# A change to a kernel

A Trainium2 kernel in raw Bass. Each change is traced through the code before it is run; then its result is given, and at the end why.

## The inputs

From the reference program:

~~~python
D_MODEL = 1024
BATCH = 1
SEQ = 512
DEPTH = 2
F32 = jnp.float32
NORM_EPS = 1e-6
ROPE_THETA = 10000.0
HEAD_DIM = 64
ATTN_BLOCK = 128
A_HEADS = 8
A_KV_HEADS = 2
IDX_HEADS = 8
IDX_DIM = 64
A_TOPK_MAX = 256
B_WIDTH = 512
B_GROUP = 16
B_GROUPS = B_WIDTH // B_GROUP
B_STATE = 64
C_HEADS = 8
C_KV_HEADS = 2
CMP_LEN = 32
CMP_STRIDE = 16
CMP_HIDDEN = 256
SLC_LEN = 64
SLC_TOPN = 16
WIN = 512
C_BLOCK = 64
FORCE_SCORE = 1e9
D_HEADS = 4
D_KDIM = 64
D_VDIM = 128
GATE_RANK = 16
GATE_TAU = 16.0
GLA_CHUNK = 32
PEER_HEADS = 8
PEER_KEYS = 128
PEER_EXPERTS = PEER_KEYS * PEER_KEYS
PEER_QDIM = 256
PEER_TOPK = 16
PEER_BLOCK = 128
MIX_WIDTH = A_HEADS * HEAD_DIM + B_WIDTH
EVEN_COLS = (A_HEADS * HEAD_DIM, A_KV_HEADS * HEAD_DIM, A_KV_HEADS * HEAD_DIM,
             IDX_HEADS * IDX_DIM, IDX_DIM, IDX_HEADS, B_WIDTH)
kernel_name = 'hybrid_dsa_s5_nsa_gla_peer'
~~~

The reference program's inputs, by name, type and shape:

~~~text
x: float32 [1, 512, 1024]
l0_mix_norm: float32 [1024]
l0_w_in: float32 [1024, 1864]
l0_a_q_gain: float32 [64]
l0_a_k_gain: float32 [64]
l0_s5_log_dt: float32 [32]
l0_s5_a_re: float32 [32, 64]
l0_s5_a_im: float32 [32, 64]
l0_s5_b_re: float32 [32, 64, 16]
l0_s5_b_im: float32 [32, 64, 16]
l0_s5_c_re: float32 [32, 16, 64]
l0_s5_c_im: float32 [32, 16, 64]
l0_s5_d: float32 [32, 16]
l0_s5_w_glu: float32 [512, 512]
l0_s5_b_glu: float32 [512]
l0_w_out: float32 [1024, 1024]
l0_ffn_norm: float32 [1024]
l0_peer_wq: float32 [1024, 2048]
l0_peer_subkeys: float32 [8, 2, 128, 128]
l0_peer_u: float32 [16384, 1024]
l0_peer_v: float32 [16384, 1024]
l1_mix_norm: float32 [1024]
l1_w_in: float32 [1024, 2856]
l1_c_q_gain: float32 [64]
l1_c_k_gain: float32 [64]
l1_nsa_cmp_pos: float32 [32, 64]
l1_nsa_k_w1: float32 [2048, 256]
l1_nsa_k_w2: float32 [256, 64]
l1_nsa_v_w1: float32 [2048, 256]
l1_nsa_v_w2: float32 [256, 64]
l1_gla_w_gate: float32 [16, 256]
l1_gla_b_gate: float32 [256]
l1_gla_o_gain: float32 [128]
l1_w_out: float32 [1024, 1024]
l1_ffn_norm: float32 [1024]
l1_peer_wq: float32 [1024, 2048]
l1_peer_subkeys: float32 [8, 2, 128, 128]
l1_peer_u: float32 [16384, 1024]
l1_peer_v: float32 [16384, 1024]
~~~

## The kernel

This version passes the check below. Parts that the changes do not touch are left out, as marked.

~~~python
from contextlib import ExitStack
import numpy as np
import concourse.bass as bass
from concourse import mybir
F32 = mybir.dt.float32
F32R = mybir.dt.float32r
U32 = mybir.dt.uint32
ALU = mybir.AluOpType
ACT = mybir.ActivationFunctionType
AX = mybir.AxisListType
ds = bass.ds
P = 128
D = 1024
KD = D // P
SEQ = 512
NT = SEQ // P
HD = 64
# ... lines 18 to 20 left out
TAKEN = -3e38
LEAD = 1
S5_G, S5_C, S5_P = 32, 16, 64
S5_L = 8
S5_NC = SEQ // S5_L
S5_GP = S5_G // 2
WIDTH_B = S5_G * S5_C
L0_COLS = dict(q=(0, 512), k=(512, 128), v=(640, 128), iq=(768, 512), ik=(1280, 64), iw=(1344, 8), u=(1352, 512))
# ... lines 29 to 31 left out
L0_WIDTH = 1352
L1_WIDTH = 2856
TOPK_ATT = 128
CMP_LEN, CMP_STRIDE, CMP_HID = 32, 16, 256
NCMP = (SEQ - CMP_LEN) // CMP_STRIDE + 1
GLA_H, GLA_K, GLA_V, GLA_C = 4, 64, 128, 32
GLA_N = SEQ // GLA_C
PEER_H, PEER_K, PEER_TOP = 8, 128, 16
NLIST = 2 * PEER_H
PART_T = 64
# ... lines 42 to 54 stand in the diff
        return [self.stack.enter_context(self.nc.psum_tensor(f"{self.tag}_{name}{i}", [P, 512], F32))
                for i in range(n)]
    def sem(self, name):
        Tiles.opened.append(self.nc.alloc_semaphore(f"{self.tag}_{name}"))
        return Tiles.opened[-1]
    def sems(self, name, n):
# ... lines 61 to 72 stand in the diff
    Tiles.opened.clear()
    nc.all_engine_barrier()
class Chain:
    def __init__(self, eng, sem):
        self.eng, self.sem, self.n, self.off = eng, sem, 0, 0
    def put(self, ins):
        self.n += 1
        ins.then_inc(self.sem, 1)
    def link(self, ins):
        self.put(ins)
# ... lines 83 to 88 left out
class Consts:
    def __init__(self, nc, t, tables):
        self.loaded = t.stack.enter_context(nc.semaphore("constants_loaded"))
        self.n = 16 * len(tables)
        self.tile, self.src = {}, tables
        for name, ap in tables.items():
            self.tile[name] = t.sb(name, list(ap.shape))
# ... lines 96 to 108 left out
def load_all(nc, t, c, x_in, x):
    x_loaded = t.sem("x_loaded")
    with nc.Block() as block:
        @block.sync
        def _(sp):
            sp.dma_start(x[:], x_in.rearrange("(t p) d -> p t d", p=P)).then_inc(x_loaded, 16)
            for name, ap in c.src.items():
                sp.dma_start(c[name][:], ap).then_inc(c.loaded, 16)
            sp.wait_ge(x_loaded, 16)
            sp.wait_ge(c.loaded, c.n)
# ... lines 119 to 125 left out
def normed_transpose(nc, c, tag, x, gain_dram, hT):
    with Tiles(nc, tag) as t:
# ... lines 128 to 130 left out
        bank = t.banks("turned", 4)
        gain_in, ms_ready, root_ready = t.sem("gain_in"), t.sem("ms_ready"), t.sem("root_ready")
        dve, turned, taken, normed = t.sem("dve"), t.sem("turned"), t.sems("taken", 4), t.sem("normed")
        high = t.sem("high")
        block = t.block()
        @block.sync
        def _(sp):
            sp.dma_start(gain[:], gain_dram.partition_broadcast(P)).then_inc(gain_in, 16)
        @block.vector
        def _(v):
# ... lines 141 to 151 left out
            for k in range(KD):
                v.wait_ge(high, k + 1)
                v.tensor_tensor(hT[1][:, k, :], bank[k % 4][:], hT[0][:, k, :].bitcast(F32),
                                ALU.subtract).then_inc(taken[k % 4], 1)
        @block.scalar
        def _(act):
            act.wait_ge(ms_ready, 1)
            act.activation(root[:], ms[:], ACT.Sqrt).then_inc(root_ready, 1)
            for k in range(KD):
                act.wait_ge(turned, k + 1)
                act.copy(hT[0][:, k, :], bank[k % 4][:]).then_inc(high, 1)
        @block.tensor
        def _(pe):
            c.there(pe)
            pe.wait_ge(normed, NT)
            for k in range(KD):
                if k >= 4:
                    pe.wait_ge(taken[k % 4], k // 4)
# ... lines 170 to 181 stand in the diff
        w_in, high, low = t.sems("w_in", 2), t.sems("high", 2), t.leads("low", 2)
        ready, taken = t.leads("ready", 2), t.leads("taken", 2)
        block = t.block()
        @block.sync
        def _(sp):
            with sp.Fori(0, trips) as i:
                for s in range(2):
                    sp.wait_ge(low[s], LEAD + i)
                    sp.dma_start(raw[s][:], w_view[:, :, ds((i * 2 + s) * step, step)]).then_inc(w_in[s], 16)
        @block.scalar
        def _(act):
            with act.Fori(0, trips) as i:
                for s in range(2):
                    act.wait_ge(w_in[s], i * 16 + 16)
                    act.wait_ge(ready[s], LEAD + i * NT)
                    act.copy(halves[s][0][:], raw[s][:]).then_inc(high[s], 1)
        @block.gpsimd
        def _(pool):
            with pool.Fori(0, trips) as i:
                for s in range(2):
                    pool.wait_ge(high[s], i + 1)
                    pool.tensor_tensor(halves[s][1][:], raw[s][:], halves[s][0][:].bitcast(F32),
                                       ALU.subtract).then_inc(low[s], 1)
        @block.tensor
        def _(pe):
            with pe.Fori(0, trips) as i:
                for s in range(2):
                    pe.wait_ge(low[s], LEAD + i + 1)
                    pe.wait_ge(taken[s], LEAD + i * NT)
                    for m in range(NT):
                        for k in range(kk):
                            mm = passes(pe, bank[s * 4 + m][:, 0:step], [h[:, k, m * P:(m + 1) * P] for h in lhsT],
                                        [h[:, k, :] for h in halves[s]], k == 0, k == kk - 1)
                        mm.then_inc(ready[s], 1)
        @block.vector
        def _(v):
            with v.Fori(0, trips) as i:
                for s in range(2):
                    for m in range(NT):
                        out = dst[:, m, ds((i * 2 + s) * step, step)]
                        v.wait_ge(ready[s], LEAD + i * NT + m + 1)
                        if add:
                            ins = v.tensor_tensor(out, bank[s * 4 + m][:, 0:step], out, ALU.add)
# ... lines 225 to 232 stand in the diff
        ms, root, r = [t.sb(n, [rows, nt, widest]) for n in ("ms", "root", "r")]
        gains = [g for _, g in jobs if g is not None]
        gain = t.sb("gain", [rows, max(len(gains), 1), HD])
        dve, ms_ready, root_ready, gain_in = t.sem("dve"), t.sem("ms_ready"), t.sem("root_ready"), t.sem("gain_in")
        block = t.block()
        @block.sync
        def _(sp):
            for n, g in enumerate(gains):
                sp.dma_start(gain[:, n, :], g.partition_broadcast(rows)).then_inc(gain_in, 16)
        @block.vector
        def _(v):
            ch = Chain(v, dve)
            n = 0
            for a, g in jobs:
# ... lines 247 to 260 left out
                cs, sn = [bc(m, 2, heads) for m in (cos, sin)]
# ... lines 262 to 267 left out
                ch.put(v.tensor_tensor(x1, a1, a2, ALU.subtract))
                ch.link(v.tensor_tensor(x2, b1, b2, ALU.add))
        @block.scalar
        def _(act):
            n = 0
            for a, g in jobs:
                if g is not None:
                    few = slice(0, a.shape[2])
                    n += 1
                    act.wait_ge(ms_ready, n)
                    act.activation(root[:, :, few], ms[:, :, few], ACT.Sqrt).then_inc(root_ready, 1)
def turn(nc, c, tag, blocks, zero=()):
    with Tiles(nc, tag) as t:
        bank = t.banks("turned", 4)
        turned, taken, high = t.sem("turned"), t.sems("taken", 4), t.sem("high")
        block = t.block()
        split = isinstance(blocks[0][0], tuple)
        @block.tensor
        def _(pe):
            c.there(pe)
            for n, (dst, srcs, rows) in enumerate(blocks):
                if n >= 4:
                    pe.wait_ge(taken[n % 4], n // 4)
# ... lines 291 to 300 left out
        def _(pool):
            for z in zero:
                pool.memset(z, 0.0)
        @block.vector
        def _(v):
            for n, (dst, _, _) in enumerate(blocks):
                if split:
                    v.wait_ge(high, n + 1)
                    v.tensor_tensor(dst[1], turned_block(n), dst[0].bitcast(F32),
                                    ALU.subtract).then_inc(taken[n % 4], 1)
                elif n % 2 == 0:
                    v.wait_ge(turned, n + 1)
                    v.tensor_copy(dst, turned_block(n)).then_inc(taken[n % 4], 1)
        @block.scalar
        def _(act):
            for n, (dst, _, _) in enumerate(blocks):
                if split:
                    act.wait_ge(turned, n + 1)
                    act.copy(dst[0], turned_block(n)).then_inc(high, 1)
                elif n % 2 == 1:
                    act.wait_ge(turned, n + 1)
                    act.copy(dst, turned_block(n)).then_inc(taken[n % 4], 1)
def index_scores(nc, c, tag, iq, iw, ikT, score):
    with Tiles(nc, tag) as t:
# ... lines 325 to 328 left out
        bank = t.banks("s", NT - 1)
        q_staged, q_turned, q_there = t.sem("q_staged"), t.lead("q_turned"), t.sem("q_there")
        s_ready, rel_ready, rel_used, cleared = t.lead("s_ready"), t.lead("rel_ready"), t.lead("rel_used"), t.sem("clr")
        block = t.block()
        M = NT - 1
        @block.gpsimd
        def _(pool):
            pool.memset(score[:], 0.0).then_inc(cleared, 1)
            pool.memset(staged[:], 0.0).then_inc(cleared, 1)
            pool.wait_ge(cleared, 2)
            with pool.Fori(0, NH) as h:
                pool.wait_ge(q_turned, LEAD + h)
                pool.tensor_copy(staged[:, :, 0:HD], iq[:, :, ds(h * HD, HD)]).then_inc(q_staged, 1)
# ... lines 342 to 356 left out
        def _(act):
            with act.Fori(0, NH) as h:
                act.wait_ge(q_turned, LEAD + h + 1)
                act.wait_ge(s_ready, LEAD + h * M)
                act.copy(qT[:], bank_q[:]).then_inc(q_there, 1)
                for m in range(1, NT):
                    act.wait_ge(s_ready, LEAD + h * M + m)
                    act.wait_ge(rel_used, LEAD + h * M)
                    act.activation(rel[m - 1][:], bank[m - 1][:, 0:(m + 1) * P], ACT.Relu,
                                   scale=HD ** -0.5).then_inc(rel_ready, 1)
        @block.vector
        def _(v):
            v.wait_ge(cleared, 2)
            with v.Fori(0, NH) as h:
                for m in range(1, NT):
                    s = score[:, m, 0:(m + 1) * P]
                    v.wait_ge(rel_ready, LEAD + h * M + m)
                    v.wait_ge(rel_used, LEAD + h * M)
                    v.scalar_tensor_tensor(out=s, in0=rel[m - 1][:], scalar=iw[:, m, ds(h, 1)], in1=s,
                                           op0=ALU.mult, op1=ALU.add).then_inc(rel_used, 1)
# ... lines 377 to 380 left out
        block = t.block()
# ... lines 382 to 408 left out
        block = t.block()
        @block.vector
        def _(v):
            ch = Chain(v, dve)
            c.there(v)
            ch.link(v.memset(bias[:], 0.0))
            for m in range(NT):
                ch.link(v.tensor_copy(bias[:, m, m * P:(m + 1) * P], c["causal"][:]))
def attention(nc, c, tag, qT, kT, vals, bias, out, gate=None, add=False):
    with Tiles(nc, tag) as t:
# ... lines 419 to 428 left out
        block = t.block()
# ... lines 430 to 437 left out
        def _(pe):
# ... lines 439 to 456 left out
            def step(r, g, then):
# ... lines 458 to 471 left out
            trips(pe, step)
        @block.scalar
        def _(act):
            def place(r, g):
                act.wait_ge(s_ready, (r * 2 + g + 1) * NT)
                act.copy(q[g][:], qT[:, ds(r + g * TRIPS, 1), :].rearrange("p a n -> p (a n)")).then_inc(q_there, 1)
            def step(r, g, then):
# ... lines 479 to 485 left out
            trips(act, step)
        @block.vector
        def _(v):
# ... lines 489 to 499 left out
            def output(r, g, m):
                o = out[:, m, ds((r + g * TRIPS) * HD, HD)]
                v.wait_ge(o_ready, (r * 2 + g) * NT + m + 1)
                if add:
                    ins = v.scalar_tensor_tensor(out=o, in0=bank_o[m % 2][:, 0:HD], scalar=rden[:, m:m + 1],
                                                 in1=o, op0=ALU.mult, op1=ALU.add)
                else:
                    ins = v.tensor_scalar(o, bank_o[m % 2][:, 0:HD], rden[:, m:m + 1], None, ALU.mult)
                ins.then_inc(o_taken[m % 2], 1)
            def step(r, g, then):
# ... lines 510 to 527 left out
                output(r, g, NT - 1)
            for m in range(NT):
                add_bias(0, 0, m)
            per = 2 if gate is None else 3
            with v.Fori(0, TRIPS - 1) as r:
                ch.enter(r, 2 * per)
                step(r, 0, (r, 1))
                step(r, 1, (r + 1, 0))
# ... lines 536 to 546 stand in the diff
        bank = t.banks("out", 4)
        bank_t = t.banks("t", 4)
        w_in, high, low = t.sems("w_in", 2), t.sem("high"), t.sem("low")
        ready, taken, turned = t.sem("ready"), t.sem("taken"), t.sem("turned")
        early_moved, moved = t.sem("early_moved"), t.sem("moved")
        block = t.block()
        @block.sync
        def _(sp):
            for s in range(2):
                sp.dma_start(raw[s][:], w_view[:, :, s * STEP:(s + 1) * STEP]).then_inc(w_in[s], 16)
        @block.gpsimd
        def _(pool):
            for s in range(2):
                pool.wait_ge(high, s + 1)
                pool.tensor_tensor(halves[s][1][:], raw[s][:], halves[s][0][:].bitcast(F32),
                                   ALU.subtract).then_inc(low, 1)
        @block.tensor
        def _(pe):
            for s in range(2):
                pe.wait_ge(low, s + 1)
                if s:
                    pe.wait_ge(taken, PAIRS)
                for l in range(PAIRS):
                    for k in range(KD):
                        mm = passes(pe, bank[l][:, 0:STEP],
                                    [h[:, k, l:SEQ:PAIRS] for h in hT],
                                    [h[:, k, :] for h in halves[s]], k == 0, k == KD - 1)
                    mm.then_inc(ready, 1)
            c.there(pe)
            pe.wait_ge(taken, 2 * PAIRS)
            for g in range(S5_G):
                b = g // 4 % 4
                if g % 4 == 0 and g >= 16:
                    pe.wait_ge(moved, g // 4 - 3)
                mm = pe.transpose(bank_t[b][0:64, (g % 4) * P:(g % 4 + 1) * P],
                                  u_sb[:, g, :, :].rearrange("p l c -> p (l c)"), c["ident"][:])
                if g % 4 == 3:
                    mm.then_inc(turned, 1)
        @block.scalar
        def _(act):
# ... lines 587 to 609 stand in the diff
            t.sb(n, [P, S5_GP]) for n in ("dt", "dlr", "mag", "th", "nn", "red", "half", "sin_t", "sin_h", "cos_t",
# ... lines 611 to 617 stand in the diff
        every = {**raw, **raw3}
        @block.sync
        def _(sp):
            for n, tile in every.items():
                sp.dma_start(tile[:], ins[n]).then_inc(loaded, 16)
        @block.scalar
        def _(act):
            act.wait_ge(loaded, 16 * len(every))
            act.activation(dt[:], raw["log_dt"][:], ACT.Exp).then_inc(act_out, 1)
            act.wait_ge(act_in, 1)
            act.activation(mag[:], dlr[:], ACT.Exp).then_inc(act_out, 1)
            act.wait_ge(act_in, 2)
            act.activation(sin_t[:], red[:], ACT.Sin).then_inc(act_out, 1)
            act.activation(sin_h[:], half[:], ACT.Sin).then_inc(act_out, 1)
        @block.vector
        def _(v):
            ch = Chain(v, dve)
            def tt(out, a, b, op):
                ch.link(v.tensor_tensor(out, a, b, op))
# ... lines 637 to 640 left out
            tt(th[:], dt[:], li, ALU.mult)
# ... lines 642 to 655 left out
            tt(cos_t[:], sin_h[:], sin_h[:], ALU.mult)
# ... lines 657 to 662 left out
            for l in range(2, S5_L + 1):
# ... lines 664 to 667 left out
                ch.put(v.tensor_tensor(pr[:, :, l], u1[:], u2[:], ALU.subtract))
                ch.link(v.tensor_tensor(pi[:, :, l], fr[:], fi[:], ALU.add))
            tt(u1[:], lr, lr, ALU.mult)
            tt(u2[:], li, li, ALU.mult)
            tt(den[:], u1[:], u2[:], ALU.add)
            ch.link(v.reciprocal(den[:], den[:]))
            ch.link(v.tensor_scalar(nn[:], ar, -1.0, None, ALU.add))
            tt(u1[:], nn[:], lr, ALU.mult)
            tt(u2[:], ai, li, ALU.mult)
            tt(fr[:], u1[:], u2[:], ALU.add)
            tt(fr[:], fr[:], den[:], ALU.mult)
            tt(u1[:], ai, lr, ALU.mult)
            tt(u2[:], nn[:], li, ALU.mult)
            tt(fi[:], u1[:], u2[:], ALU.subtract)
            tt(fi[:], fi[:], den[:], ALU.mult)
            br, bi = raw3["b_re"][:], raw3["b_im"][:]
            frb, fib = bc(fr[:], 2, S5_C), bc(fi[:], 2, S5_C)
            tt(bb[:, 0], frb, br, ALU.mult)
            tt(t3[:], fib, bi, ALU.mult)
            tt(bb[:, 0], bb[:, 0], t3[:], ALU.subtract)
            tt(bb[:, 1], frb, bi, ALU.mult)
            tt(t3[:], fib, br, ALU.mult)
            tt(bb[:, 1], bb[:, 1], t3[:], ALU.add)
            for n, part in enumerate((cos_t, sin_t, mag)):
                ch.put(v.tensor_copy(step[:, n, :], part[:]))
            for l in range(S5_L):
                ch.put(v.tensor_copy(qr[:, :, l], pr[:, :, S5_L - 1 - l]))
                ch.put(v.tensor_copy(qi[:, :, l], pi[:, :, S5_L - 1 - l]))
            v.wait_ge(dve, ch.n)
            sh = [P, S5_GP, S5_L, S5_C]
            qrb, qib = bc(qr[:], 3, S5_C), bc(qi[:], 3, S5_C)
            bbr, bbi = bc(bb[:, 0], 2, S5_L), bc(bb[:, 1], 2, S5_L)
            tl = tmp[:, :, 0:S5_L, :]
            tt(vr[:], qrb, bbr, ALU.mult)
            tt(tl, qib, bbi, ALU.mult)
            tt(vr[:], vr[:], tl, ALU.subtract)
            tt(vi[:], qrb, bbi, ALU.mult)
            tt(tl, qib, bbr, ALU.mult)
            tt(vi[:], vi[:], tl, ALU.add)
# ... lines 707 to 717 stand in the diff
    with Tiles(nc, tag) as t:
        toep = t.sb("toep", [P, S5_G, LC])
        prod = t.sb("prod", [P, 4, S5_GP, S5_NC])
        kern = prod[0:S5_C].rearrange("p a g m -> p (a g m)").rearrange("p (g n) -> p g n", n=LC)
        skip, dd = t.sb("skip", [S5_C, S5_G]), t.sb("dd", [S5_C, S5_G, S5_C])
        xs = t.sb("xs", [P, 2, S5_GP, S5_NC])
        st = t.sb("st", [P, 2, S5_GP, S5_NC + 1])
        rot, pw = t.sb("rot", [P, 2, S5_GP, S5_NC]), t.sb("pw", [P, 2, S5_GP, 7])
        rho, decay = t.sb("rho", [P, S5_GP, 1]), t.sb("decay", [P, S5_GP, S5_NC])
        zs = t.sb("zs", [P, 2, S5_GP, S5_NC])
        u1, u2 = t.sb("u1", [P, S5_GP, 1]), t.sb("u2", [P, S5_GP, 1])
        bank = t.banks("b", 8)
# ... lines 730 to 732 left out
        block = t.block()
        @block.gpsimd
        def _(pool):
            pool.memset(toep[:], 0.0).then_inc(cleared, 1)
        @block.sync
        def _(sp):
            sp.dma_start(skip[:], ins["d_skip"]).then_inc(skip_in, 16)
            sp.wait_ge(cleared, 1)
            sp.wait_ge(k_there, 1)
            for l in range(S5_L):
                sp.dma_start(toep[l * S5_C:(l + 1) * S5_C, :, l * S5_C:LC],
                             kern[:, :, 0:LC - l * S5_C]).then_inc(toep_in, 16)
        @block.tensor
        def _(pe):
            for g in range(S5_G):
                lo, gp = 64 * (g % 2), g // 2
                out = bank[4 * (g % 2) + gp // 4][0:S5_C, (gp % 4) * LC:(gp % 4 + 1) * LC]
                pe.matmul(out, bb[lo:lo + 64, 0, gp, :], car[lo:lo + 64, gp, 0:S5_L, :], start=True, stop=False)
                mm = pe.matmul(out, bb[lo:lo + 64, 1, gp, :], cai[lo:lo + 64, gp, 0:S5_L, :], start=False, stop=True)
            mm.then_inc(k_ready, 1)
            pe.wait_ge(k_there, 1)
            for g in range(S5_G):
                lo, gp = 64 * (g % 2), g // 2
                for ri in range(2):
                    out = bank[2 * ri + gp // 8][lo:lo + 64, (gp % 8) * S5_NC:(gp % 8 + 1) * S5_NC]
                    mm = pe.matmul(out, vT[:, ri, gp, lo:lo + 64], U[:, g, :], start=True, stop=True)
            mm.then_inc(x_ready, 1)
            pe.wait_ge(toep_in, 16 * S5_L)
            pe.wait_ge(scanned, 2)
            for g in range(S5_G):
                lo, gp = 64 * (g % 2), g // 2
                out = bank[4 * (g % 2) + gp // 4][0:S5_NC, (gp % 4) * LC:(gp % 4 + 1) * LC]
                pe.matmul(out, U[:, g, :], toep[:, g, :], start=True, stop=False)
                pe.matmul(out, st[lo:lo + 64, 0, gp, 0:S5_NC], car[lo:lo + 64, gp, 1:S5_L + 1, :], start=False,
                          stop=False)
                mm = pe.matmul(out, st[lo:lo + 64, 1, gp, 0:S5_NC], cai[lo:lo + 64, gp, 1:S5_L + 1, :], start=False,
# ... lines 769 to 772 left out
        def _(v):
            ch = Chain(v, dve)
            def rotate(out, a, b, back):
# ... lines 776 to 781 left out
                ch.put(v.tensor_tensor(out[0], p[0], p[1], ALU.add if back else ALU.subtract))
                ch.link(v.tensor_tensor(out[1], p[2], p[3], ALU.subtract if back else ALU.add))
# ... lines 784 to 791 left out
            ch.put(v.tensor_copy(rho[:], step[:, 2, :].unsqueeze(2)))
            for n in range(2):
                ch.put(v.tensor_copy(angle[n], step[:, n, :].unsqueeze(2)))
# ... lines 795 to 806 left out
            for b in range(6):
                k = 2 ** b
                rotate([rot[:, n, :, k:2 * k] for n in range(2)], [rot[:, n, :, 0:k] for n in range(2)],
                       [pw[:, n, :, b:b + 1].broadcast_to([P, S5_GP, k]) for n in range(2)], False)
            ch.link(v.tensor_copy(decay[:], rho[:].broadcast_to([P, S5_GP, S5_NC])))
            ch.link(v.memset(decay[:, :, 0:1], 0.0))
            v.wait_ge(k_ready, 1)
            for b in range(8):
                ch.put(v.tensor_copy(kern[:, 8 * (b % 4) + b // 4:8 * (b % 4) + 8:2, :],
                                     bank[b][0:S5_C, :].rearrange("p (g n) -> p g n", g=4)))
# ... lines 817 to 819 left out
            ch.link(v.tensor_tensor(dd[:], bc(c["ident"][0:S5_C, 0:S5_C], 1, S5_G), bc(skip[:], 2, S5_C), ALU.mult))
            v.tensor_tensor(kern[:, :, 0:S5_C], kern[:, :, 0:S5_C], dd[:], ALU.add).then_inc(k_there, 1)
            ch.put(v.memset(st[:], 0.0))
# ... lines 823 to 828 left out
            v.wait_ge(toep_in, 16 * S5_L)
# ... lines 830 to 840 left out
            for n, op in enumerate((ALU.subtract, ALU.add)):
                v.tensor_tensor(st[:, n, :, 1:S5_NC + 1], prod[:, 2 * n], prod[:, 2 * n + 1],
                                op).then_inc(scanned, 1)
        @block.scalar
        def _(act):
            y_view = y_sb[:].rearrange("p l (g c) -> p g l c", c=S5_C)
            for n in range(8):
                quad, par = n // 2, n % 2
                act.wait_ge(y_ready, n + 1)
                act.activation(y_view[:, 8 * quad + par:8 * quad + 8:2],
                               bank[4 * par + quad][0:S5_NC, :].rearrange("p (g l c) -> p g l c", g=4, l=S5_L),
                               ACT.Gelu_apprx_tanh)
def glu(nc, c, tag, yT, w, b, oT):
    K = WIDTH_B // P
    with Tiles(nc, tag) as t:
        wb, bias, sg = t.sb("w", [P, K, WIDTH_B]), t.sb("bias", [P, K]), t.sb("sg", [P, K, SEQ])
        gated, high = t.sem("gated"), t.sem("high")
        bank = t.banks("z", K)
        loaded, z_ready, sg_ready = t.sem("loaded"), t.sem("z_ready"), t.sem("sg_ready")
        block = t.block()
        @block.sync
        def _(sp):
            sp.dma_start(wb[:], w.rearrange("(k p) n -> p k n", p=P)).then_inc(loaded, 16)
            sp.dma_start(bias[:], b).then_inc(loaded, 16)
        @block.tensor
        def _(pe):
            pe.wait_ge(loaded, 32)
            for f in range(K):
                for k in range(K):
                    mm = pe.matmul(bank[f][:], wb[:, k, f * P:(f + 1) * P], yT[:, k, :], start=k == 0, stop=k == K - 1)
                mm.then_inc(z_ready, 1)
        @block.scalar
        def _(act):
            act.wait_ge(loaded, 32)
            for f in range(K):
                act.wait_ge(z_ready, f + 1)
                act.activation(sg[:, f, :], bank[f][:], ACT.Sigmoid, bias=bias[:, f:f + 1]).then_inc(sg_ready, 1)
            for f in range(K):
                act.wait_ge(gated, f + 1)
                act.copy(oT[0][:, f, :], sg[:, f, :]).then_inc(high, 1)
        @block.vector
        def _(v):
            for f in range(K):
                v.wait_ge(sg_ready, f + 1)
                v.tensor_tensor(sg[:, f, :], yT[:, f, :], sg[:, f, :], ALU.mult).then_inc(gated, 1)
            for f in range(K):
                v.wait_ge(high, f + 1)
                v.tensor_tensor(oT[1][:, f, :], sg[:, f, :], oT[0][:, f, :].bitcast(F32), ALU.subtract)
def halves(t, name, shape):
    return [t.sb(f"{name}{half}", shape, F32R) for half in "hl"]
def layer0_mixer(nc, c, x, a):
# ... lines 892 to 925 stand in the diff
            o_a = t.sb("o", [P, NT, SEQ])
            q, k, ik = cols("q"), cols("k"), cols("ik")
            turn(nc, c, "tk", [(kT[0:HD, g, :], [k[:, m, g * HD:(g + 1) * HD] for m in range(NT)], HD)
                               for g in range(2)] + [(ikT[0:HD, :], [ik[:, m, :] for m in range(NT)], HD)] +
                 [(qT[0:HD, h, :], [q[:, m, h * HD:(h + 1) * HD] for m in range(NT)], HD) for h in range(NH)],
                 zero=[kT[HD:P], ikT[HD:P], qT[HD:P]])
            scale_small(nc, c, "iw", iw, cols("iw"), 8 ** -0.5)
            index_scores(nc, c, "ix", cols("iq"), iw, ikT, score)
            select_keys(nc, c, "se", score, bias)
            attention(nc, c, "at", qT, kT, cols("v"), bias, o_a)
            turn(nc, c, "to", [(tuple(o[:, f, :] for o in oT), [o_a[:, m, f * P:(f + 1) * P] for m in range(NT)], P)
                               for f in range(4)])
        project(nc, c, "po", oT, a["l0_w_out"], D, D // 4, x, add=True)
def scale_small(nc, c, tag, out, src, by):
    with Tiles(nc, tag) as t:
        block = t.block()
        @block.vector
        def _(v):
            v.tensor_scalar(out[:], src, by, None, ALU.mult)
def compress(nc, c, tag, cols, a, kcT, vc):
    NB, L = 32, CMP_LEN
    with Tiles(nc, tag) as t:
# ... lines 948 to 954 left out
        srcs = [cols(n) for n in ("kc", "vc")]
# ... lines 956 to 964 left out
            def _(sp):
                sp.dma_start(posT[:], a["l1_nsa_cmp_pos"]).then_inc(small_in, 16)
                for n, name in enumerate(("l1_nsa_k_w2", "l1_nsa_v_w2")):
                    sp.dma_start(w2[n][:], a[name].rearrange("(m p) d -> p m d", p=P)).then_inc(small_in, 16)
                for n, name in enumerate(("l1_nsa_k_w1", "l1_nsa_v_w1")):
                    if n:
                        sp.wait_ge(h_ready, 1)
                    sp.dma_start(w1[:], a[name].rearrange("(l d) h -> d l h", d=HD)).then_inc(w1_in, 16)
            @block.gpsimd
            def _(pool):
                for n in range(2):
                    pool.memset(blk[n][:], 0.0).then_inc(cleared, 1)
# ... lines 977 to 1012 left out
            def _(act):
                for n in range(2):
                    act.wait_ge(h_ready, n + 1)
                    for m in range(2):
                        act.activation(hid[:, n, m, :], bank[2 * n + m][:, 0:2 * NB],
                                       ACT.Gelu_apprx_tanh).then_inc(h_there, 1)
        prepare_heads(nc, c, tag + "p", [(kc[:], a["l1_c_k_gain"])], c["ccos"][:], c["csin"][:])
        turn(nc, c, tag + "u", [(kcT[0:HD].rearrange("p g n -> p (g n)"), [kc[:, 0, 0, :]], HD)], zero=[kcT[HD:P]])
def compressed_attention(nc, c, tag, qT, kcT, vc, out, gate):
    NB, SAME = 32, NH // 2
    with Tiles(nc, tag) as t:
# ... lines 1024 to 1031 left out
        block = t.block()
        @block.gpsimd
        def _(pool):
            pool.memset(vals[:], 0.0).then_inc(cleared, 1)
# ... lines 1036 to 1060 left out
        def _(act):
            act.wait_ge(cleared, 1)
            for g in range(2):
                for r in range(SAME):
                    act.copy(vals[r * NB:(r + 1) * NB, g, r * HD:(r + 1) * HD], vc[:, g, :]).then_inc(placed, 1)
# ... lines 1066 to 1068 left out
            for g in range(2):
                act.wait_ge(t_ready, g + 1)
                act.copy(pT[g][:], bank_t[g][:]).then_inc(pT_there, 1)
        @block.vector
        def _(v):
# ... lines 1074 to 1076 left out
            for g in range(2):
# ... lines 1078 to 1082 left out
                v.tensor_tensor(sm[g][:], sm[g][:], mx[g][:].broadcast_to(full), ALU.subtract).then_inc(m_ready, 1)
# ... lines 1084 to 1099 left out
def gla_decays(nc, c, tag, cols, a, qd, ki, kd, dec, la):
    W = GLA_H * GLA_K
    with Tiles(nc, tag) as t:
        lowT, wg, bg = t.sb("lowT", [16, SEQ]), t.sb("wg", [16, W]), t.sb("bg", [P, W])
        lg, e1 = t.sb("lg", [P, NT, W]), t.sb("e1", [P, NT, W])
        bank = t.banks("b", 8)
# ... lines 1106 to 1109 left out
        block = t.block()
        low, gq, gk = cols("glow"), cols("gq"), cols("gk")
        @block.sync
        def _(sp):
            sp.dma_start(wg[:], a["l1_gla_w_gate"]).then_inc(loaded, 16)
            sp.dma_start(bg[:], a["l1_gla_b_gate"].partition_broadcast(P)).then_inc(loaded, 16)
# ... lines 1116 to 1137 left out
        def _(act):
            act.wait_ge(turned, 1)
            act.copy(lowT[:], bank[0][0:16, :]).then_inc(low_there, 1)
# ... lines 1141 to 1170 left out
def gla_mix(nc, c, tag, gv, qdT, kiT, kd, dec, o):
    C4 = P // GLA_C
    with Tiles(nc, tag) as t:
# ... lines 1174 to 1178 left out
        block = t.block()
        @block.gpsimd
        def _(pool):
            pool.memset(att[:], 0.0).then_inc(cleared, 1)
            pool.memset(state[:, 0], 0.0).then_inc(cleared, 1)
# ... lines 1184 to 1216 left out
        def _(v):
# ... lines 1218 to 1220 left out
            for m in range(NT):
                v.wait_ge(a_ready, m + 1)
                for h in range(GLA_H):
                    ins = v.copy_predicated(att[:, m, h, :], c["upto"][:].bitcast(U32), bank_a[m % 2][:, h * P:(h + 1) * P])
                ins.then_inc(a_there, 1)
                for n in range(C4):
                    at = m * C4 + n
                    v.wait_ge(u_ready, at + 1)
                    for h in range(GLA_H):
                        ins = v.scalar_tensor_tensor(out=state[:, at + 1, h, :], in0=state[:, at, h, :],
# ... lines 1231 to 1233 left out
                    ins.then_inc(u_there, 1)
                    v.wait_ge(u_there, at + 1)
        @block.scalar
        def _(act):
            for m in range(NT):
                act.wait_ge(o_ready, m + 1)
                act.copy(o[:, m, :], bank_o[m % 2][:]).then_inc(o_taken, 1)
# ... lines 1241 to 1246 left out
        block = t.block()
# ... lines 1248 to 1250 left out
        def _(sp):
            sp.dma_start(gb[:], gain.partition_broadcast(P)).then_inc(gain_in, 16)
        @block.scalar
        def _(act):
            act.activation(sg[:], gr, ACT.Sigmoid).then_inc(sg_ready, 1)
            act.wait_ge(ms_ready, 1)
            act.activation(root[:], ms[:], ACT.Sqrt).then_inc(root_ready, 1)
# ... lines 1258 to 1272 left out
        block = t.block()
        @block.scalar
        def _(act):
            act.activation(gates[:], src.rearrange("p m (h b) -> p m b h", b=3), ACT.Sigmoid)
def layer1_mixer(nc, c, x, a):
    with Tiles(nc, "l1in") as inner:
        qkv = inner.sb("qkv", [P, NT, L1_WIDTH])
        with Tiles(nc, "l1h") as t:
            hT = halves(t, "hT", [P, KD, SEQ])
            normed_transpose(nc, c, "n1", x, a["l1_mix_norm"], hT)
            project(nc, c, "p1", hT, a["l1_w_in"], L1_WIDTH, L1_WIDTH // 6, qkv)
        oT = halves(inner, "oT", [P, KD, SEQ])
        def cols(name, heads=None):
            o, n = L1_COLS[name]
            v = qkv[:, :, o:o + n]
            return v.rearrange("p t (h d) -> p t h d", h=heads) if heads else v
# ... lines 1289 to 1322 left out
def retrieve(nc, c, tag, xs, wq, subkeysT, gates, rows, cols, uT, hmat):
    with Tiles(nc, tag) as t:
# ... lines 1325 to 1350 left out
        block = t.block()
# ... lines 1352 to 1402 left out
        def _(pool):
            def columns(h):
                for s in range(2):
                    pool.wait_ge(high[s], h + 1)
                    pool.tensor_tensor(wb[s][1][:], raw[s][:], wb[s][0][:].bitcast(F32),
                                       ALU.subtract).then_inc(low[s], 1)
            def head(h, more):
                for q in range(4):
                    b = q % 2
                    pool.wait_ge(u_high[b], used(h, q) + 1)
                    pool.tensor_tensor(u_half[b][1][:], u_raw[b][:], u_half[b][0][:].bitcast(F32),
                                       ALU.subtract).then_inc(u_low[b], 1)
# ... lines 1415 to 1418 left out
        def _(act):
            def columns(h):
                for s in range(2):
                    act.wait_ge(wq_in[s], h * 16 + 16)
                    act.wait_ge(q_ready[s], LEAD + h)
                    act.copy(wb[s][0][:], raw[s][:]).then_inc(high[s], 1)
            def split(h, q):
# ... lines 1426 to 1428 left out
                act.copy(u_half[b][0][:], u_raw[b][:]).then_inc(u_high[b], 1)
# ... lines 1430 to 1437 left out
            def head(h, more):
                split(h, 0)
                split(h, 1)
                for s in range(2):
                    act.wait_ge(q_ready[s], LEAD + h + 1)
                    act.wait_ge(s_ready[s], LEAD + h)
                    act.copy(qT[s][:], bank_q[s][:]).then_inc(q_there[s], 1)
# ... lines 1445 to 1456 left out
        def _(v):
# ... lines 1458 to 1462 left out
            def best16(src, spare, values, indices, done=None):
# ... lines 1464 to 1468 left out
                for m in range(NT):
                    ins = v.match_replace(spare(m), values[:, m, 0:8], src(m), TAKEN)
                    if m < NT - 1 or done is None:
                        ch.put(ins)
                    else:
                        ins.then_inc(done[0], 1)
# ... lines 1475 to 1510 left out
            v.tensor_tensor(g4, g4, peak[:].broadcast_to(full), ALU.subtract).then_inc(e_ready, 1)
# ... lines 1512 to 1515 left out
def spread_gates(nc, c, tag, gT, rT, cT, gmat, xs, uT, hmat):
    FEW, GROUPS = 4, 4
    STEP = FEW * GROUPS
    trips = PART_T // STEP
    with Tiles(nc, tag) as t:
        wide = [t.sb(f"wide{s}", [P, PEER_K, PART_T]) for s in range(2)]
        left, right = [[t.sb(f"{n}{g}", [P, FEW, P]) for g in range(GROUPS)] for n in ("left", "right")]
        bank = t.banks("g", GROUPS)
        made, gated, spread, taken, stored = [
# ... lines 1525 to 1530 left out
        block = t.block()
        EARLY = SEQ // STEP
        def walk(eng, body, before=lambda *now: None, after=lambda *now: None):
# ... lines 1534 to 1545 left out
        def _(v):
# ... lines 1547 to 1552 left out
            def split(n, part, j, used, b):
# ... lines 1554 to 1557 left out
                v.tensor_tensor(u_half[b][1][:], u_raw[j][:], u_half[b][0][:].bitcast(F32),
                                ALU.subtract).then_inc(u_low[b], 1)
            walk(v, body, before=split)
        @block.gpsimd
        def _(pool):
            def body(tok, at, n, o, s, g):
                pool.wait_ge(made[g], LEAD + n * 2 + 1)
                pool.tensor_tensor(left[g][:], left[g][:], bc(gT[:, ds(tok, FEW)], 2, P),
                                   ALU.mult).then_inc(gated[g], 1)
            walk(pool, body)
        @block.tensor
        def _(pe):
            def body(tok, at, n, o, s, g):
                pe.wait_ge(gated[g], LEAD + n + 1)
                pe.wait_ge(made[g], LEAD + n * 2 + 2)
                pe.wait_ge(taken[g], LEAD + n)
# ... lines 1574 to 1586 left out
        def _(act):
            def body(tok, at, n, o, s, g):
                act.wait_ge(spread[g], LEAD + n + 1)
                act.wait_ge(stored[s], LEAD + o * 16)
                act.copy(wide[s][:, :, ds(at, FEW)],
                         bank[g][:].rearrange("p (q b) -> p b q", q=FEW)).then_inc(taken[g], 1)
                if at == PART_T - FEW:
                    for k in range(GROUPS):
                        act.wait_ge(taken[k], LEAD + n + 1)
# ... lines 1596 to 1619 left out
class Set:
    def __init__(self, n, quad, j):
        self.n, self.quad, self.j = n, quad, j
        self.early, self.order, self.place = j % 2 == 1, quad * 2 + j % 4 // 2, j // 2 % 2
# ... lines 1624 to 1627 left out
def all_experts(nc, c, tag, xs, uT, v_tab, gmat, hmat, x):
# ... lines 1629 to 1633 left out
    with Tiles(nc, tag) as t:
# ... lines 1635 to 1648 left out
        block = t.block()
# ... lines 1650 to 1673 left out
        def _(pool):
            pool.memset(y[:], 0.0).then_inc(cleared, 1)
# ... lines 1676 to 1723 left out
        def _(act):
            def split_u(s):
# ... lines 1726 to 1728 left out
                act.copy(u_half[s.place][0][:], u_raw[s.place][:]).then_inc(uh_made, 1)
            def hidden(s):
# ... lines 1731 to 1741 left out
                act.copy(p_half[s.j][0][:], prod[s.j % 2][:]).then_inc(ph_made, 1)
            def behind(s):
                act.wait_ge(v_in[s.j % PART], s.quad * 16 + 16)
                act.wait_ge(y_ready, OUTS + s.quad * OUTS)
                act.copy(v_half[s.j % PART][0][:], v_raw[s.j % PART][:]).then_inc(vh_made, 1)
# ... lines 1747 to 1750 left out
        def _(v):
            def low(halves, raw, n, made, done):
                v.wait_ge(made, n + 1)
                v.tensor_tensor(halves[1][:], raw[:], halves[0][:].bitcast(F32), ALU.subtract).then_inc(done, 1)
# ... lines 1755 to 1797 left out
        block = t.block()
        @block.sync
        def _(sp):
            sp.dma_start(out.rearrange("(t p) d -> p t d", p=P), x[:]).then_inc(stored, 16)
            sp.wait_ge(stored, 16)
# ... lines 1803 to 1815 left out
def host_tables():
# ... lines 1817 to 1822 left out
    cos, sin = rope(np.arange(SEQ))
# ... lines 1824 to 1833 left out
        "cos": tiles(cos), "sin": tiles(sin),
# ... lines 1835 to 1878 left out
~~~

## The check

Each version is built for the chip and then run in the instruction-level simulator with its race detector on. The run must end, and the outputs must be finite and agree with the reference within bounds. A version can fail by a data race, a semaphore race, a deadlock, NaN or inf, wrong values, a read of memory that it has not written, or a refusal by the build. The simulator fills memory that was never written with NaN and refuses most reads of bytes that still belong to an earlier tile.

## Change 1, to the kernel above

~~~diff
--- before.py
+++ after.py
@@ -42,13 +42,16 @@
 PARTS = SEQ // PART_T
 class Tiles:
     opened = []
-    def __init__(self, nc, tag):
-        self.nc, self.tag, self.stack = nc, tag, ExitStack()
+    def __init__(self, nc, tag, shared=None):
+        self.nc, self.tag, self.shared = nc, tag, shared
+        self.stack = shared.stack if shared else ExitStack()
+        self.running = None
     def __enter__(self):
-        self.stack.__enter__()
+        if not self.shared:
+            self.stack.__enter__()
         return self
     def __exit__(self, *a):
-        return self.stack.__exit__(*a)
+        return None if self.shared else self.stack.__exit__(*a)
     def sb(self, name, shape, dt=F32):
         return self.stack.enter_context(self.nc.sbuf_tensor(f"{self.tag}_{name}", shape, dt))
     def banks(self, name, n=1):
@@ -61,12 +64,20 @@
         return [self.sem(f"{name}{i}") for i in range(n)]
     def lead(self, name, by=LEAD):
         sem = self.sem(name)
-        self.nc.sync.sem_inc(sem, by)
+        if self.shared:
+            @self.shared.running.sync
+            def _(sp):
+                sp.sem_inc(sem, by)
+        else:
+            self.nc.sync.sem_inc(sem, by)
         return sem
     def leads(self, name, n):
         return [self.lead(f"{name}{i}") for i in range(n)]
     def block(self):
-        return self.stack.enter_context(self.nc.Block())
+        if self.shared:
+            return self.shared.running
+        self.running = self.stack.enter_context(self.nc.Block())
+        return self.running
 def end_half(nc):
     nc.all_engine_barrier()
     nc.clear_and_free_semaphores(Tiles.opened)
@@ -170,12 +181,12 @@
                 for i in range(NT):
                     mm = pe.transpose(bank[k % 4][:, i * P:(i + 1) * P], xn[:, i, k * P:(k + 1) * P], c["ident"][:])
                 mm.then_inc(turned, 1)
-def project(nc, c, tag, lhsT, w, width, step, dst, add=False):
+def project(nc, c, tag, lhsT, w, width, step, dst, add=False, shared=None):
     w_view = w.rearrange("(k p) n -> p k n", p=P)
     kk = w_view.shape[1]
     trips = width // (2 * step)
     assert trips * 2 * step == width
-    with Tiles(nc, tag) as t:
+    with Tiles(nc, tag, shared) as t:
         raw = [t.sb(f"raw{s}", [P, kk, step]) for s in range(2)]
         halves = [[t.sb(f"w{s}{half}", [P, kk, step], F32R) for half in "hl"] for s in range(2)]
         bank = t.banks("out", 8)
@@ -225,8 +236,8 @@
                         else:
                             ins = v.tensor_copy(out, bank[s * 4 + m][:, 0:step])
                         ins.then_inc(taken[s], 1)
-def prepare_heads(nc, c, tag, jobs, cos, sin):
-    with Tiles(nc, tag) as t:
+def prepare_heads(nc, c, tag, jobs, cos, sin, shared=None):
+    with Tiles(nc, tag, shared) as t:
         rows, nt = jobs[0][0].shape[0], jobs[0][0].shape[1]
         widest = max(a.shape[2] for a, _ in jobs)
         ta, tb = t.sb("ta", [rows, nt, widest, HD]), t.sb("tb", [rows, nt, widest, HD])
@@ -536,11 +547,11 @@
             ch.leave(TRIPS - 1)
             step(TRIPS - 1, 0, (TRIPS - 1, 1))
             step(TRIPS - 1, 1, None)
-def s5_inputs(nc, c, tag, hT, w, U):
+def s5_inputs(nc, c, tag, hT, w, U, shared=None):
     off = L0_COLS["u"][0]
     w_view = w.rearrange("(k p) n -> p k n", p=P)[:, :, off:off + WIDTH_B]
     PAIRS, STEP, HALF = S5_L // 2, WIDTH_B // 2, S5_G // 2
-    with Tiles(nc, tag) as t:
+    with Tiles(nc, tag, shared) as t:
         raw = [t.sb(f"raw{s}", [P, KD, STEP]) for s in range(2)]
         halves = [[t.sb(f"w{s}{half}", [P, KD, STEP], F32R) for half in "hl"] for s in range(2)]
         u_sb = t.sb("u", [P, S5_G, PAIRS, S5_C])
@@ -587,23 +598,23 @@
             for s in range(2):
                 act.wait_ge(w_in[s], 16)
                 act.copy(halves[s][0][:], raw[s][:]).then_inc(high, 1)
+            for s in range(2):
+                for l in range(PAIRS):
+                    act.wait_ge(ready, s * PAIRS + l + 1)
+                    act.copy(u_sb[:, s * HALF:(s + 1) * HALF, l, :],
+                             bank[l][:, 0:STEP].rearrange("p (g c) -> p g c", c=S5_C)).then_inc(taken, 1)
             for n in range(S5_G // 4):
                 act.wait_ge(early_moved, n + 1)
                 src = bank_t[n % 4][0:64, :].rearrange("p (g n q) -> p g n q", g=4, q=2)
                 act.copy(U[64:128, 4 * n:4 * n + 4, :], src[:, :, :, 1]).then_inc(moved, 1)
         @block.vector
         def _(v):
-            for s in range(2):
-                for l in range(PAIRS):
-                    v.wait_ge(ready, s * PAIRS + l + 1)
-                    v.tensor_copy(u_sb[:, s * HALF:(s + 1) * HALF, l, :],
-                                  bank[l][:, 0:STEP].rearrange("p (g c) -> p g c", c=S5_C)).then_inc(taken, 1)
             for n in range(S5_G // 4):
                 v.wait_ge(turned, n + 1)
                 src = bank_t[n % 4][0:64, :].rearrange("p (g n q) -> p g n q", g=4, q=2)
                 v.tensor_copy(U[0:64, 4 * n:4 * n + 4, :], src[:, :, :, 0]).then_inc(early_moved, 1)
-def s5_tables(nc, c, tag, ins, vr, vi, car, cai, step, bb):
-    with Tiles(nc, tag) as t:
+def s5_tables(nc, c, tag, ins, vr, vi, car, cai, step, bb, tmp, shared=None):
+    with Tiles(nc, tag, shared) as t:
         raw = {n: t.sb(n, [P, S5_GP]) for n in ("log_dt", "a_re", "a_im")}
         raw3 = {n: t.sb(n, [P, S5_GP, S5_C]) for n in ("b_re", "b_im", "c_re", "c_im")}
         dt, dlr, mag, th, nn, red, half, sin_t, sin_h, cos_t, den, u1, u2, fr, fi = [
@@ -611,7 +622,6 @@
                                           "den", "u1", "u2", "fr", "fi")]
         pr, pi = t.sb("pr", [P, S5_GP, S5_L + 1]), t.sb("pi", [P, S5_GP, S5_L + 1])
         qr, qi = t.sb("qr", [P, S5_GP, S5_L]), t.sb("qi", [P, S5_GP, S5_L])
-        tmp = t.sb("tmp", [P, S5_GP, S5_L + 1, S5_C])
         t3 = t.sb("t3", [P, S5_GP, S5_C])
         loaded, dve, act_in, act_out = t.sem("loaded"), t.sem("dve"), t.sem("act_in"), t.sem("act_out")
         block = t.block()
@@ -707,11 +717,11 @@
             prb, pib = bc(pr[:], 3, S5_C), bc(pi[:], 3, S5_C)
             cr, ci = bc(raw3["c_re"][:], 2, S5_L + 1), bc(raw3["c_im"][:], 2, S5_L + 1)
             tt(car[:], prb, cr, ALU.mult)
-            tt(tmp[:], pib, ci, ALU.mult)
-            tt(car[:], car[:], tmp[:], ALU.subtract)
+            tt(tmp, pib, ci, ALU.mult)
+            tt(car[:], car[:], tmp, ALU.subtract)
             tt(cai[:], pib, cr, ALU.mult)
-            tt(tmp[:], prb, ci, ALU.mult)
-            tt(cai[:], cai[:], tmp[:], ALU.add)
+            tt(tmp, prb, ci, ALU.mult)
+            tt(cai[:], cai[:], tmp, ALU.add)
             ch.link(v.tensor_scalar(cai[:], cai[:], -1.0, None, ALU.mult))
 def s5_scan(nc, c, tag, ins, U, vT, car, cai, step, bb, y_sb):
     LC = S5_L * S5_C
@@ -892,34 +902,39 @@
     with Tiles(nc, "l0in") as inner:
         qkv = inner.sb("qkv", [P, NT, L0_WIDTH])
         U = inner.sb("U", [P, S5_G, S5_NC])
-        with Tiles(nc, "l0h") as t:
-            hT = halves(t, "hT", [P, KD, SEQ])
-            normed_transpose(nc, c, "n0", x, a["l0_mix_norm"], hT)
-            project(nc, c, "p0", hT, a["l0_w_in"][:, 0:L0_WIDTH], L0_WIDTH, L0_WIDTH // 4, qkv)
-            s5_inputs(nc, c, "u0", hT, a["l0_w_in"], U)
-        oT = halves(inner, "oT", [P, KD, SEQ])
+        hT = oT = halves(inner, "hT", [P, KD, SEQ])
         def cols(name, heads=None):
             o, n = L0_COLS[name]
             v = qkv[:, :, o:o + n]
             return v.rearrange("p t (h d) -> p t h d", h=heads) if heads else v
         with Tiles(nc, "l0s") as t:
-            vT = t.sb("vT", [P, 2, S5_GP, P])
             car, cai = [t.sb(n, [P, S5_GP, S5_L + 1, S5_C]) for n in ("car", "cai")]
             step, bb = t.sb("step", [P, 3, S5_GP]), t.sb("bb", [P, 2, S5_GP, S5_C])
-            y_sb = t.sb("y", [S5_NC, S5_L, WIDTH_B])
+            vT = t.sb("vT", [P, 2, S5_GP, P])
             with Tiles(nc, "l0v") as tv:
                 vr, vi = [tv.sb(n, [P, S5_GP, S5_L, S5_C]) for n in ("vr", "vi")]
-                s5_tables(nc, c, "st", a, vr, vi, car, cai, step, bb)
+                normed_transpose(nc, c, "n0", x, a["l0_mix_norm"], hT)
+                tmp = vT[:].rearrange("p r g n -> p (r g n)")[:, 0:S5_GP * (S5_L + 1) * S5_C]\
+                    .rearrange("p (g l c) -> p g l c", g=S5_GP, c=S5_C)
+                with Tiles(nc, "l0p") as both:
+                    both.block()
+                    s5_tables(nc, c, "st", a, vr, vi, car, cai, step, bb, tmp, shared=both)
+                    project(nc, c, "p0", hT, a["l0_w_in"][:, 0:L0_WIDTH], L0_WIDTH, L0_WIDTH // 4, qkv, shared=both)
+                with Tiles(nc, "l0q") as both:
+                    both.block()
+                    prepare_heads(nc, c, "ph", [(cols("k", 2), a["l0_a_k_gain"]), (cols("q", 8), a["l0_a_q_gain"]),
+                                                (cols("iq", 8), None), (cols("ik", 1), None)],
+                                  c["cos"][:], c["sin"][:], shared=both)
+                    s5_inputs(nc, c, "u0", hT, a["l0_w_in"], U, shared=both)
                 turn(nc, c, "tu", [(vT[:, ri, 4 * b:4 * b + 4, :].rearrange("p g n -> p (g n)"),
                                     [s[:, gp, :, :].rearrange("p l c -> p (l c)") for gp in range(4 * b, 4 * b + 4)], P)
                                    for ri, s in enumerate((vr, vi)) for b in range(4)])
+            y_sb = t.sb("y", [S5_NC, S5_L, WIDTH_B])
             s5_scan(nc, c, "sc", a, U, vT, car, cai, step, bb, y_sb)
             yT = t.sb("yT", [P, 4, SEQ])
             turn(nc, c, "ty", [(yT[:, f, :].rearrange("p (n l) -> p l n", l=S5_L),
                                 [y_sb[:, l, f * P:(f + 1) * P] for l in range(S5_L)], P) for f in range(4)])
             glu(nc, c, "gl", yT, a["l0_s5_w_glu"], a["b_glu"], [o[:, 4:8, :] for o in oT])
-        prepare_heads(nc, c, "ph", [(cols("q", 8), a["l0_a_q_gain"]), (cols("k", 2), a["l0_a_k_gain"]),
-                                    (cols("iq", 8), None), (cols("ik", 1), None)], c["cos"][:], c["sin"][:])
         with Tiles(nc, "l0a") as t:
             qT, kT, ikT = t.sb("qT", [P, NH, SEQ]), t.sb("kT", [P, 2, SEQ]), t.sb("ikT", [P, SEQ])
             score, bias, iw = t.sb("score", [P, NT, SEQ]), t.sb("bias", [P, NT, SEQ]), t.sb("iw", [P, NT, 8])
~~~

### Trace

1. The hunks, in order.
   - `Tiles` gains `shared`, `running`. A shared `Tiles` borrows the owner's stack and block, and `lead` issues its increment inside the shared block's sync program.
   - `project`, `prepare_heads`, `s5_inputs` and `s5_tables` take `shared`.
   - `s5_inputs`: the eight PSUM-to-`u_sb` copies move from vector to scalar (banks `out` 0 to 3, semaphores `ready`, `taken`).
   - `s5_tables`: `tmp` becomes an argument and its own tile is gone.
   - `layer0_mixer`: `hT` and `oT` become one pair; `vT` lends its bytes to `tmp`; tables run with `project` in block `l0p`; `prepare_heads` (k before q) runs with `s5_inputs` in block `l0q`; `y_sb` is allocated later.

2. `Tiles`. Does a shared inner `Tiles` close anything early? `return None if self.shared else self.stack.__exit__(*a)` leaves the stack to `both`. `both.block()` comes first in each group, so `self.shared.running` is set before `t.leads` and `t.block()` use it. Tiles are now entered after the Block, so they are released just before the Block closes. The next allocation comes only after `both` exits, so reused bytes are used after the Block's end. Names carry tags `st`, `p0`, `ph`, `u0`, which differ. Nothing fails here. How the builder joins several bodies given to one engine is not printed.

3. Leads in `l0p`. The sync program becomes: seven table loads, six `sem_inc(sem, 1)`, then the `Fori`. Can a wait be met by the wrong increment?
   - Trip 0, s=0: `sp.wait_ge(low[s], LEAD + i)` needs 1. Pool's first increment of `low[0]` comes after `high`, hence after `w_in`, hence after that wait. Only the lead can meet it.
   - Scalar's `ready[s] >= 1` needs the lead. PE increments `ready[s]` only after `low[s] >= 2`, later in the chain.
   - PE's `taken[s] >= 1` likewise: vector adds to `taken` only after PE's `ready`.
   - All six leads precede the first weight DMA in sync's program, and every other increment descends from that DMA.
   - Width 1352, step 338 gives two trips. Trip 1: sync waits `low >= 2`, PE `low >= 3` and `taken >= 5`, scalar `ready >= 5`; one trip supplies exactly 1 + 1 and 1 + 4.
   
   No semaphore race follows.

4. Deadlock in `l0p`? Scalar runs tables first: `loaded` 112 (3 + 4 loads of 16), then `act_out`/`act_in` with vector. Vector runs the tables chain first. Neither waits on anything from `project`. Sync waits on nothing in the tables part. Afterwards scalar and vector enter `project` in turn; PE and pool simply wait until then. PSUM is used only by `project` (eight banks). The order is acyclic.

5. `tmp` in `vT`. Elements per partition: 16·9·16 = 2304 against vT's 2·16·128 = 4096. The slice is contiguous and `g=16, c=16` gives l=9. `tl = tmp[:, :, 0:S5_L, :]` gives l=8, matching `vr`. Every use writes it before reading on the same chain: `tt(tmp, pib, ci, ALU.mult)` then `tt(car[:], car[:], tmp, ...)`, with `ch.link` between. Does an old value leak into `vT`? `turn` "tu" covers ri 0..1 and b 0..3, four gp each, so all 4096 columns are rewritten, after two blocks have closed. `s5_scan` reads that. Closed.

6. `hT` is `oT`. Both are F32R halves of [P, KD, SEQ]. Once `normed_transpose` has filled it, the readers of hT are `project` (`l0p`) and `s5_inputs` (`l0q`). Writers as oT are `glu` on `4:8` and `turn` "to" on `0:4`, both later blocks. `project` "po" reads columns 0..7, all written by those two. No stale half remains.

7. `l0q`, `s5_inputs` on scalar. Scalar's list: two square roots for heads, then `high` 1 and 2, then eight copies, then the `moved` copies.
   - s=0: PE needs `low >= 1`, fills banks 0..3, `ready` 1..4. Scalar's second `high` depends only on `w_in[1]`, not on PE, so it is passed.
   - Copies for s=0 raise `taken` to 4; PE's `pe.wait_ge(taken, PAIRS)` passes, and banks are overwritten only after being read.
   - s=1 gives `ready` 5..8, `taken` 8, and `pe.wait_ge(taken, 2 * PAIRS)` orders all `u_sb` writes before the transposes.
   - Transposes: `turned` n+1, vector `early_moved`, scalar `moved`. At g=16 PE asks `moved >= 1`, at g=28 `moved >= 4`. Scalar reaches the `moved` copies only after its eight copies, which need nothing from them.
   
   Vector's remaining part waits only on `turned`. During s=0 PE writes bank l+1 while scalar reads bank l: different banks. The PSUM page lets ScalarE read PSUM; the output is SBUF F32 of [P, 16, 16] against 256 columns. Legal.

8. `prepare_heads` beside it. Vector and scalar do their heads work first. Scalar waits `ms_ready` 1 and 2; vector's statistics need qkv, complete since `l0p`, and `gain_in` from sync, whose gain loads come before the weight loads. No dependence on s5 work. The k-first order: `rows, nt` from [P, 4, 2, 64] are still 128 and 4, `widest` is 8 by `max`, `gains` follows job order, and scalar takes `few` from each job. The interior lines 247 to 260 are left out; gains and jobs are listed in one order. qkv is not touched by `s5_inputs`, and `U`, `u_sb` are not touched by heads. No shared bytes.

9. Cross-engine races between the parts of `l0p`: tables write `car`, `cai`, `step`, `bb`, `vr`, `vi`, `vT`; `project` writes qkv and its own tiles, reading hT. These are disjoint.

10. Space, bytes per partition.
   - Standing: qkv 21632, U 8192, hT 32768, car/cai 18432, step and bb 2240, vT 16384, vr/vi 16384: 116032. x adds 16384, giving 132416.
   - `l0p`: tables 8448, `project` 21632 + 43264: 205760.
   - `l0q`: `s5_inputs` 16384 + 32768 + 8192, heads 16384 + 384 + 512: 207040.
   
   The SBUF page gives about 208 KiB usable, so about 5,800 remain for constants and any other standing tile. The old `s5_scan` stage, with oT, vT and y_sb standing, came to about 205440 with the same constants, so the new peak is about 1.6 KiB above one that fit. The printed constants (ident, causal, upto, cos, sin, small ccos/csin) come to roughly 2.8 KiB if cos and sin are half-head tables. The full list is in left-out lines 1817 to 1878, so the total cannot be closed exactly; what is printed fits.

11. `y_sb` after `l0v`: it is first written by `s5_scan`'s Gelu copies and was not used earlier. `turn` "ty" reads it after that block. Closed.

12. Weighing. The riskiest new access is `tmp` in vT, closed by the full rewrite in `turn` "tu"; next is scalar's `u_sb` write, closed by `pe.wait_ge(taken, 2 * PAIRS)`. The leads are ordered through the first weight DMA. The residual doubts are the close space total and the builder's handling of repeated engine bodies in one Block, neither of which shows a fault in print. The forecast is a pass.

Verdict before the run: it passes the check (chance of passing: 78 in 100).

### Result

The version passed the check.

## Why change 1 passed

A near version deadlocked:

~~~text
DeadlockException: Deadlock detected!
simulate(): machine quiescent with 7 timeline(s) still parked — deadlock:
  Core 0: SP waits for PL, PL waits for ACT, ACT waits for SP.
  The program has branches, so an instruction said to be still to come may never run.
  Core 0: SP is stuck at I-15654 (FusedRegOps, just before kernel.py:196): p0_low0 (Sem121) is 0 and must be >= 1. PL I-453 (TensorTensor, kernel.py:209) would add 1, but PL is stuck at it.
  Core 0: PL is stuck at I-453 (TensorTensor, kernel.py:209): p0_high0 (Sem119) is 0 and must be >= 1. ACT I-437 (TensorCopy, kernel.py:203) would add 1, but comes 1 instruction after I-15657, where ACT is stuck.
[cut]
~~~

From that version to this one:

~~~diff
--- before.py
+++ after.py
@@ -65,5 +65,10 @@
     def lead(self, name, by=LEAD):
         sem = self.sem(name)
-        self.nc.sync.sem_inc(sem, by)
+        if self.shared:
+            @self.shared.running.sync
+            def _(sp):
+                sp.sem_inc(sem, by)
+        else:
+            self.nc.sync.sem_inc(sem, by)
         return sem
     def leads(self, name, n):
~~~

Moving `project` into a shared block breaks most easily at the lead increments, because `t.leads(...)` now runs after `both.block()` has opened the Block. In this version `lead` registers `sp.sem_inc(sem, by)` through `@self.shared.running.sync`, so the increment sits in the block's sync program, after the table loads and ahead of the body that holds `sp.wait_ge(low[s], LEAD + i)`. Trip 0 then finds `low[0]` at 1.

The near version kept `self.nc.sync.sem_inc(sem, by)` for every `Tiles`. Its run shows `p0_low0` at 0 while SP must see 1. The weight DMA behind that wait is never issued, ACT is stuck before its copy, `p0_high0` is not raised, and Pool's subtract, the one named as able to add 1, is stuck on it. The only differing lines are those of `lead`, so the bare increment took no effect before SP reached the wait. Where the builder placed it is not shown; likely it landed outside the block's sync body, behind the wait.

The rule is from the code and the message: where the engine that issues a preset also waits on it, as SP does on `low`, the preset must come earlier in that engine's program than the wait. In the passing kernel before the change, `lead` ran before `t.block()`.

On a chip. No chip run of this version is shown, and a pass in the simulator leaves that open.

The trace in hindsight. The forecast was right. Step 3 decided it: "all six leads precede the first weight DMA in sync's program", which is exactly what the near version lost.



Recounted: 7 loads give 112; 1352 / (2·338) gives two trips; `tmp` takes 2304 of 4096 elements.

The result settles the doubts about repeated engine bodies in one Block and about space, both of which rested on left-out lines or the builder.

To carry over. When a kernel stage is moved into an already open Block, check that each semaphore preset its waits count on is issued before the Block opens or inside that Block's program for the engine that issues it, ahead of the first wait that needs it.
